# A change to a kernel

A Trainium2 kernel in Tile. Each change is traced through the code before it is run; then its result is given, and at the end why.

## The inputs

From the reference program:

~~~python
D_MODEL = 1024
BATCH = 1
SEQ = 1024
DEPTH = 1
A_WIDTH = D_MODEL // 2
A_HEAD = 64
A_HEADS = A_WIDTH // A_HEAD
A_DECAY_RANK = 64
A_ICLR_RANK = 64
A_GATE_RANK = 128
GN_EPS = 64e-5
B_WIDTH = D_MODEL // 2
B_BLOCKS = 8
B_BLOCK = B_WIDTH // B_BLOCKS
CONV_WIDTH = 4
LRU_C = 8.0
IN_COLS = 3 * A_WIDTH + 2 * B_WIDTH + 2 * D_MODEL
N_GROUPS = 4
EXPERTS_PER_GROUP = 8
N_EXPERTS = N_GROUPS * EXPERTS_PER_GROUP
TOP_K = 2
D_EXPERT = 256
EPS = 1e-6
kernel_name = 'hybrid_rwkv7_rglru_hmoe_adaln'
~~~

The reference program's inputs, by name, type and shape:

~~~text
x: float32 [1, 1024, 1024]
c: float32 [1, 1024]
w_ada: float32 [1, 1024, 6144]
b_ada: float32 [1, 6144]
g_mix: float32 [1, 1024]
w_in: float32 [1, 1024, 4608]
mu_rkv: float32 [1, 1536]
mu_wag: float32 [1, 3, 1024]
w0: float32 [1, 512]
w1: float32 [1, 1024, 64]
w2: float32 [1, 64, 512]
a0: float32 [1, 512]
a1: float32 [1, 1024, 64]
a2: float32 [1, 64, 512]
g1: float32 [1, 1024, 128]
g2: float32 [1, 128, 512]
k_k: float32 [1, 512]
k_a: float32 [1, 512]
r_k: float32 [1, 8, 64]
lnx_g: float32 [1, 512]
lnx_b: float32 [1, 512]
conv_w: float32 [1, 4, 1, 512]
conv_b: float32 [1, 512]
w_rgate: float32 [1, 8, 64, 64]
b_rgate: float32 [1, 512]
w_igate: float32 [1, 8, 64, 64]
b_igate: float32 [1, 512]
lam: float32 [1, 512]
p_a: float32 [1, 512, 1024]
p_b: float32 [1, 512, 1024]
w_out: float32 [1, 1024, 1024]
g_ffn: float32 [1, 1024]
w_rg: float32 [1, 1024, 4]
b_rg: float32 [1, 4]
w_re: float32 [1, 1024, 32]
b_re: float32 [1, 32]
w1e: float32 [1, 32, 1024, 256]
w3e: float32 [1, 32, 1024, 256]
w2e: float32 [1, 32, 256, 1024]
g_final: float32 [1024]
w_ada_f: float32 [1024, 2048]
b_ada_f: float32 [2048]
~~~

## The kernel

This version passes the check below. Parts that the changes do not touch are left out, as marked.

~~~python
import math
from contextlib import ExitStack
import numpy as np
import concourse.bass as bass
import concourse.tile as tile
from concourse import mybir
F32 = mybir.dt.float32
F32R = mybir.dt.float32r
BF = mybir.dt.bfloat16
I32 = mybir.dt.int32
AF = mybir.ActivationFunctionType
OP = mybir.AluOpType
AX = mybir.AxisListType
PSUM = bass.MemoryType.PSUM
DRAM = bass.MemoryType.DRAM
NRAW = 8
C0 = math.exp(-0.5)
EPS = 1e-6
# ... lines 19 to 25 stand in the diff
    VOFF[_n] = (_o, _w)
    _o += _w
NV = _o
def layout(inp):
    f = {k: np.asarray(v) for k, v in inp.items()}
    cols = lambda v: np.ascontiguousarray(v.reshape(-1, 128).T)
    mu = f["mu_rkv"][0]
    parts = {
        "mu_r": cols(mu[:512]), "mu_k": cols(mu[512:1024]), "mu_v": cols(mu[1024:]),
        "mu_wag": cols(f["mu_wag"][0].reshape(-1)),
        "w0": cols(f["w0"][0]), "a0": cols(f["a0"][0]), "k_k": cols(f["k_k"][0]),
        "k_a": cols(f["k_a"][0]), "r_k": cols(f["r_k"][0].reshape(-1)),
# ... lines 38 to 45 stand in the diff
    out = {}
    out["vec"] = np.concatenate([parts[n] for n, _ in VEC], axis=1)
# ... lines 48 to 65 stand in the diff
    w13 = np.concatenate([f["w1e"][0].reshape(32, 8, 128, 256), f["w3e"][0].reshape(32, 8, 128, 256)], axis=3)
    w13 = w13.transpose(0, 2, 1, 3).reshape(32, 128, 4096)
    w2e = f["w2e"][0].reshape(32, 2, 128, 1024).transpose(0, 2, 1, 3).reshape(32, 128, 2048)
    out["we"] = np.concatenate([w13, w2e], axis=2)
    return {k: np.ascontiguousarray(v) for k, v in out.items()}
class Stop(Exception):
    pass
def build(tc, A, out, dump=None, stop=None):
    with ExitStack() as top:
        try:
            _build(tc, A, out, dump or {}, stop, top)
        except Stop:
            pass
def _build(tc, A, out, dump, stop, top):
    nc = tc.nc
    V, S, T, P, Y = nc.vector, nc.scalar, nc.tensor, nc.gpsimd, nc.sync
    def dmp(name, ap, idx=slice(None)):
        if name in dump:
            Y.dma_start(dump[name][idx], ap)
    def pool(name, bufs, space=None, side=None):
        kw = {} if space is None else dict(space=space)
        if side is not None:
            kw["side"] = side
        return tc.tile_pool(name=name, bufs=bufs, reuse_waits="tile", **kw)
    const = top.enter_context(pool("const", 1))
    front = top.enter_context(ExitStack())
    wpool = front.enter_context(pool("wpool", 2))
    psum = front.enter_context(pool("psum", 1, PSUM))
    dram = top.enter_context(tc.tile_pool(name="dram", bufs=2, space=DRAM))
    vec = const.tile([128, NV], F32, name="vec")
    Y.dma_start(vec, A["vec"])
    def col(name, i):
        o, w = VOFF[name]
        return vec[:, o + i:o + i + 1]
    def cols(name):
        o, w = VOFF[name]
        return vec[:, o:o + w]
    rel = const.tile([128, 128], F32, name="rel")
    P.iota(rel, pattern=[[1, 128]], base=0, channel_multiplier=-1, allow_small_or_imprecise_dtypes=True)
    ident = const.tile([128, 128], F32, name="ident")
    V.tensor_scalar(ident, rel, 0.0, None, op0=OP.is_equal)
# ... lines 107 to 136 left out
    P.iota(xinit, pattern=[[-4, 8], [1, 32]], base=0, channel_multiplier=0,
           allow_small_or_imprecise_dtypes=True)
    V.tensor_scalar(xinit, xinit, qcol, 0.0, op0=OP.subtract, op1=OP.is_equal)
    epsc = const.tile([128, 4], F32, name="epsc")
    V.memset(epsc[:, 0:1], EPS)
    V.memset(epsc[:, 1:2], 1.0)
    V.memset(epsc[:, 2:3], -1.0)
# ... lines 144 to 148 left out
        V.tensor_scalar(yi, x.bitcast(I32), 1, None, op0=OP.arith_shift_right)
# ... lines 150 to 155 left out
    der = const.tile([128, 80], F32, name="der")
    dcol = {}
    dn = [0]
    def derive(name, n):
        dcol[name] = der[:, dn[0]:dn[0] + n]
        dn[0] += n
        return dcol[name]
    V.tensor_scalar(derive("om_rkv", 12), vec[:, VOFF["mu_r"][0]:VOFF["mu_r"][0] + 12], -1.0, 1.0,
                    op0=OP.mult, op1=OP.add)
    V.tensor_scalar(derive("om_wag", 24), cols("mu_wag"), -1.0, 1.0, op0=OP.mult, op1=OP.add)
    V.tensor_scalar(derive("w0h", 4), cols("w0"), 0.5, None, op0=OP.mult)
    V.tensor_scalar(derive("a0h", 4), cols("a0"), 0.5, None, op0=OP.mult)
    V.tensor_scalar(derive("nkk", 4), cols("k_k"), -1.0, None, op0=OP.mult)
    V.tensor_scalar(derive("kkh", 4), cols("k_k"), 0.5, None, op0=OP.mult)
    V.tensor_scalar(derive("brh", 4), cols("b_r"), 0.5, None, op0=OP.mult)
    V.tensor_scalar(derive("bih", 4), cols("b_i"), 0.5, None, op0=OP.mult)
    V.tensor_scalar(derive("kah", 4), cols("k_a"), 0.5, None, op0=OP.mult)
    V.tensor_scalar(derive("kam", 4), cols("k_a"), -0.5, 1.0, op0=OP.mult, op1=OP.add)
    hpool = front.enter_context(pool("hpool", 1))
    hh = [hpool.tile([128, 1024], F32R, name=f"hh{k}") for k in range(8)]
    hl = [hpool.tile([128, 1024], F32R, name=f"hl{k}") for k in range(8)]
    def split_w(raw, pl, bufs=2):
        n = raw.shape[1]
        h = pl.tile([128, 512], F32R, name="wh", bufs=bufs)
        l = pl.tile([128, 512], F32R, name="wl", bufs=bufs)
# ... lines 181 to 214 stand in the diff
        S.activation(sq, xT[:, k], AF.Square)
        for hf in range(2):
            T.matmul(ssp[hf], ones, sq[:, hf * 512:hf * 512 + 512], start=(k == 0), stop=(k == 7))
    rstd = p0.tile([128, 1024], F32, name="rstd")
    for hf in range(2):
# ... lines 220 to 243 stand in the diff
        V.tensor_scalar(xT[:, k], xT[:, k], G1[:, k:k + 1], modc[:, 0, k:k + 1], op0=OP.mult, op1=OP.add)
        S.copy(hh[k], xT[:, k])
        V.tensor_sub(hl[k], xT[:, k], hh[k].bitcast(F32))
        dmp("h", xT[:, k], (slice(None), k))
    def proj(chunks, hf, ps):
        n = 8
        for k in range(n):
            wh, wl = chunks[k // 4]
            o = (k % 4) * 128
            sl = slice(hf * 512, hf * 512 + 512)
            T.matmul(ps, wh[:, o:o + 128], hh[k][:, sl], start=(k == 0), stop=False)
            T.matmul(ps, wh[:, o:o + 128], hl[k][:, sl], start=False, stop=False)
            T.matmul(ps, wl[:, o:o + 128], hh[k][:, sl], start=False, stop=(k == n - 1))
    def load_block(src, pl=wpool, nr=2, nb=2):
        ch = []
        for i in range(2):
            raw = pl.tile([128, 512], F32, name="wr", bufs=nr)
            Y.dma_start(raw, src[:, i * 512:i * 512 + 512])
            ch.append(split_w(raw, pl, nb))
        return ch
    def pj():
        return psum.tile([128, 512], F32, name="pj", bufs=1)
    banks = iter(("pj", "pg", "aq0", "aq1", "tp", "u1", "u2", "st"))
# ... lines 267 to 272 left out
    for k in range(8):
        for b in range(2):
            for n in range(2):
                wh, wl = lw[b, n, k // 4]
                o = (k % 4) * 128
                for hf in range(2):
                    ps, sl = lps[b, n, hf], slice(hf * 512, hf * 512 + 512)
                    T.matmul(ps, wh[:, o:o + 128], hh[k][:, sl], start=(k == 0), stop=False)
                    T.matmul(ps, wh[:, o:o + 128], hl[k][:, sl], start=False, stop=False)
                    T.matmul(ps, wl[:, o:o + 128], hh[k][:, sl], start=False, stop=(k == 7))
    p0s.close()
    gp = front.enter_context(pool("gp", 2))
    wfil = front.enter_context(pool("wfil", 2))
# ... lines 286 to 297 left out
    for b, dst in ((0, twa), (1, sg)):
        for hf in range(2):
# ... lines 300 to 304 left out
    S.activation(sg, sg, AF.Tanh, scale=0.5)
    V.tensor_scalar(sg, sg, 0.5, 0.5, op0=OP.mult, op1=OP.add)
# ... lines 307 to 310 left out
    yad = dram.tile([4, 128, 1024], F32, name="yad", bufs=1)
# ... lines 312 to 318 left out
    def rkv_block(blk, mu_name, p, om):
        mu = col(mu_name, p)
        dst = full.tile([128, 1024], F32, name=mu_name[-1] + "s", bufs=2 if mu_name == "mu_v" else 1)
        ch = load_block(A["win"][blk])
        cc = None
        for hf in range(2):
# ... lines 325 to 334 left out
    def inv_bcast(pss, eps):
# ... lines 336 to 339 left out
        for j in range(4):
            for h in range(2):
                T.matmul(pin[64 * h:64 * h + 64, j], inv[:, 2 * j + h:2 * j + h + 1].to_broadcast([128, 64]),
                         ident, start=True, stop=True)
# ... lines 344 to 356 left out
    def rwkv_prepare(pd, hf):
        p, wl2, ks, rs, vs = (pd[n] for n in ("p", "wl2", "ks", "rs", "vs"))
        tsl = slice(hf * 512, hf * 512 + 512)
        ps = pj()
# ... lines 361 to 368 left out
        S.activation(EP, u, AF.Exp, scale=-C0)
        S.activation(u, u, AF.Exp, scale=C0)
# ... lines 371 to 373 left out
        ps = pj()
        T.matmul(ps, wl2[64:128], twa[64:128, tsl], start=True, stop=True)
        tha = tmp.tile([128, 512], F32, name="tha")
        S.activation(tha, ps, AF.Tanh, scale=0.5, bias=dcol["a0h"][:, p:p + 1])
# ... lines 378 to 393 left out
        S.activation(tha, tha, AF.Identity, scale=dcol["kah"][:, p:p + 1], bias=dcol["kam"][:, p:p + 1])
# ... lines 395 to 403 left out
        pab = [psum.tile([128, 512], F32, name=f"aq{h}") for h in range(2)]
        for J in range(4):
            for h in range(2):
                hs = slice(64 * h, 64 * h + 64)
# ... lines 408 to 423 left out
        X = unit.tile([128, 8, 32], F32, name="X")
# ... lines 425 to 440 left out
    def unit_pre(q, J):
        hf, d2, AR, BT, KT, BH, KH, XB = (q[n] for n in ("hf", "d2", "AR", "BT", "KT", "BH", "KH", "XB"))
# ... lines 443 to 445 left out
        for h in range(2):
            hs = slice(64 * h, 64 * h + 64)
# ... lines 448 to 458 left out
        ptp = psum.tile([128, 4, 128], F32, name="tp")
# ... lines 460 to 497 left out
    def unit_steps(q, J, pre):
# ... lines 499 to 503 left out
        bank = psum.tile([128, 512], F32, name="st")
        pst = bank[:, 0:256].rearrange("p (c v) -> p c v", c=4)
        py = bank[:, 256:384]
# ... lines 507 to 513 left out
        for c in range(4):
            for h in range(2):
                hs = slice(64 * h, 64 * h + 64)
                T.matmul(pst[hs, c], Ms[hs, c], St[hs], start=False, stop=True, skip_group_check=True)
# ... lines 518 to 523 left out
            for h in range(2):
                hs = slice(64 * h, 64 * h + 64)
                T.matmul(py[hs, 32 * c:32 * c + 32], St[hs], RQ[hs, 32 * c:32 * c + 32], start=False, stop=True,
                         skip_group_check=True)
            St = Sn
        S.copy(q["yt"][:, J * 128:J * 128 + 128], py)
        pd["St"] = St
    def rwkv_finish(q):
        pd, hf, rk, yt = (q[n] for n in ("pd", "hf", "rk", "yt"))
        p, vs, g2 = pd["p"], pd["vs"], pd["g2"]
        tsl = slice(hf * 512, hf * 512 + 512)
        dmp("wkv", yt, (p, slice(None), tsl))
        yo = tmp.tile([128, 512], F32, name="u")
        S.activation(yo, yt, AF.Square)
# ... lines 538 to 541 left out
        V.scalar_tensor_tensor(yt, yt, col("lnx_g", p), pin.rearrange("p j t -> p (j t)"), op0=OP.mult, op1=OP.mult)
        pb = psum.tile([128, 512], F32, name="u1")
        T.matmul(pb, bo, rk, start=True, stop=True)
        V.tensor_mul(rk, pb, vs[:, tsl])
        V.scalar_tensor_tensor(yo, yt, col("lnx_b", p), rk, op0=OP.add, op1=OP.add)
        pg = psum.tile([128, 512], F32, name="u2")
        T.matmul(pg, g2, sg[:, tsl], start=True, stop=True)
        V.tensor_mul(yo, yo, pg)
        Y.dma_start(yad[p][:, tsl], yo)
        dmp("y_a", yo, (p, slice(None), tsl))
    gd = dram.tile([16, 128, 1024], F32, name="gd", bufs=1)
    gch = {}
    def gate_half(n, bank="pg"):
        g, hf = divmod(n, 2)
        if hf == 0:
# ... lines 557 to 593 stand in the diff
            fn(a)
            n -= 1
    def flush(n):
        while len(pend) > n:
            q, J, pre = pend.pop(0)
            unit_steps(q, J, pre)
            if J == 3:
                rwkv_finish(q)
# ... lines 602 to 608 left out
    prepare(0)
    for i in range(8):
        prepare(i + 1)
        for J in range(4):
            pend.append((Q[i], J, unit_pre(Q[i], J)))
            filler(-(-len(fill) // (32 - 4 * i - J)))
            flush(1)
# ... lines 616 to 621 stand in the diff
    Y.dma_start(wr, A["wr"])
    br = back.tile([128, 36], F32, name="br")
    Y.dma_start(br, A["br"][None, :].to_broadcast([128, 36]))
    MODS = ("gt1", "sh2", "sc2", "gt2")
# ... lines 626 to 632 stand in the diff
    yas = ExitStack()
    yap = yas.enter_context(pool("yap", 1, side="right"))
# ... lines 635 to 738 stand in the diff
    def pj3():
        return psum.tile([128, 512], F32, name="pj", bufs=4)
    rp = top.enter_context(pool("rp", 1))
    mg = p3.enter_context(pool("mg", 1))
    mh = [mg.tile([128, 1024], F32R, name=f"mh{d}") for d in range(8)]
# ... lines 744 to 789 stand in the diff
    lg, le = LG[:, :, 0:4], LG[:, :, 4:36].rearrange("p j (g e) -> p j g e", g=4)
    sm = rp.tile([128, 6, 8], F32, name="sm")
    OH = rp.tile([128, 2, 8, 4, 8], F32, name="OH")
    OHf = OH.rearrange("p a j g e -> p a j (g e)")
    Mb = rp.tile([128, 8, 32], BF, name="Mb")
    wts = rp.tile([128, 2, 8], F32, name="wts")
    ramp = rp.tile([128, 8], F32, name="ramp")
    P.iota(ramp, pattern=[[-1, 8]], base=8, channel_multiplier=0, allow_small_or_imprecise_dtypes=True)
    def choose(pl, j0, j1):
        nj = j1 - j0
        J = slice(j0, j1)
        f = lambda shape, name: pl.tile([128, nj] + shape, F32, name=f"{name}{nj}", bufs=1)
        def first_max(src, n, mx, oh, scr):
            V.tensor_reduce(mx, src, axis=AX.X, op=OP.max)
            V.tensor_tensor(scr, src, mx[:, :, None].to_broadcast([128, nj, n]), op=OP.is_equal)
            V.tensor_mul(scr, scr, ramp[:, None, 0:n].to_broadcast([128, nj, n]))
            V.tensor_reduce(sm[:, 5, J], scr, axis=AX.X, op=OP.max)
            V.tensor_tensor(oh, scr, sm[:, 5, J][:, :, None].to_broadcast([128, nj, n]), op=OP.is_equal)
# ... lines 808 to 811 left out
        ogb = og[:, :, :, None].to_broadcast([128, nj, 4, 8])
        V.tensor_mul(big, le[:, J], ogb)
        V.tensor_sub(s4, lg[:, J], sm[:, 0, J][:, :, None].to_broadcast([128, nj, 4]))
        S.activation(s4, s4, AF.Exp)
        V.tensor_reduce(ls, big.rearrange("p j g e -> p j e g"), axis=AX.X, op=OP.add)
# ... lines 817 to 819 left out
        for a, o in ((0, o1), (1, o2)):
            V.tensor_mul(OH[:, a, J], o[:, :, None, :].to_broadcast([128, nj, 4, 8]), ogb)
        V.tensor_add(Mb[:, J], OHf[:, 0, J], OHf[:, 1, J])
        V.tensor_reduce(sm[:, 1, J], s4, axis=AX.X, op=OP.add)
        V.tensor_sub(sm[:, 4, J], sm[:, 3, J], sm[:, 2, J])
        S.activation(sm[:, 4, J], sm[:, 4, J], AF.Exp)
        V.scalar_tensor_tensor(sm[:, 1, J], sm[:, 4, J], 1.0, sm[:, 1, J], op0=OP.add, op1=OP.mult)
        V.reciprocal(wts[:, 0, J], sm[:, 1, J])
        V.tensor_mul(wts[:, 1, J], wts[:, 0, J], sm[:, 4, J])
    def inv_rms(pl, s2, tag):
# ... lines 830 to 832 left out
        S.activation(q, s, AF.Sqrt, scale=1.0 / 1024, bias=epsc[:, 0:1])
# ... lines 834 to 837 left out
        V.scalar_tensor_tensor(y, t, 1.5, y, op0=OP.add, op1=OP.mult)
        return y
    with pool("xt", 1) as xt:
# ... lines 841 to 849 left out
        x1 = back.tile([128, 8, 1024], F32, name="x1")
        for t in range(8):
            Y.dma_start(x1[:, t], A["x"][t * 128:t * 128 + 128, :])
        for hf in range(2):
            sl = slice(hf * 512, hf * 512 + 512)
            for t in range(8):
# ... lines 856 to 872 left out
                pl = psum.tile([36, 128], F32, name="pl")
                for i in range(2):
# ... lines 875 to 877 left out
                    pt = psum.tile([128, 4, 128], F32, name="pt", bufs=2)
# ... lines 879 to 904 left out
    NT = NT0 + NX
# ... lines 906 to 908 left out
    with pool("psumr", 1, PSUM) as psum, pool("ro", 1, side="right") as ro:
# ... lines 910 to 917 left out
        lo = iota([128, 2], "lo", [[1, 2]], 1, 2)
        hi = iota([128, 8], "hi", [[256, 8]], 0, 0)
# ... lines 920 to 922 left out
        V.tensor_scalar(tri, rel, 0.0, None, op0=OP.is_gt)
# ... lines 924 to 947 left out
        T.matmul(pr, tri, Mb, start=True, stop=False, skip_group_check=True)
# ... lines 949 to 959 left out
        V.tensor_scalar(cmp, krow[E, 0], c(0), None, op0=OP.is_gt)
        V.tensor_reduce(c(1), cmp, axis=AX.X, op=OP.add)
        ohp = f([32, 32], "ohp")
        V.tensor_scalar(ohp, iot[E, 0:32], c(1), None, op0=OP.is_equal)
        rows = psum.tile([128, 4, 32], F32, name="rows")
        T.matmul(rows[:, 3], ecol[E].to_broadcast([32, 128]), ohp, start=True, stop=True)
        V.tensor_copy(ordi[:, 0:32], rows[:, 3])
        V.tensor_scalar(c(2), c(1), float(NB), None, op0=OP.is_lt)
        V.tensor_scalar(c(3), c(1), float(NB + N1), None, op0=OP.is_lt)
        V.tensor_scalar(c(4), c(1), float(NB), float(NF), op0=OP.min, op1=OP.add)
# ... lines 970 to 973 left out
        V.tensor_scalar(c(6), c(5), 0.5, 128.0, op0=OP.max, op1=OP.mult)
        c128 = f([32, 8], "c128")
        V.tensor_scalar(c128, mul[E], ncol, None, op0=OP.is_lt)
        V.tensor_reduce(c(7), c128, axis=AX.X, op=OP.add)
        V.tensor_sub(c(7), c(7), c(5))
        V.tensor_tensor(c(8), ncol, c(6), op=OP.is_gt)
# ... lines 980 to 997 left out
        V.tensor_reduce(rk, ov, axis=AX.X, op=OP.add)
# ... lines 999 to 1011 left out
        V.tensor_reduce(rk, ov, axis=AX.X, op=OP.add)
# ... lines 1013 to 1015 left out
        bt = lambda ap: ap.to_broadcast([128, 2, 8, NT])
# ... lines 1017 to 1019 left out
        pi = psum.tile([128, NT], F32, name="pi")
# ... lines 1021 to 1027 left out
        V.tensor_scalar(li, pi, 0.0, 4096.0, op0=OP.is_equal, op1=OP.mult)
        V.scalar_tensor_tensor(sidx, pi, -1.0, li, op0=OP.add, op1=OP.add)
        V.tensor_scalar(gidx, sidx, 1, None, op0=OP.arith_shift_right)
# ... lines 1031 to 1048 left out
    with pool("psume", 1, PSUM) as psum, pool("ew", 1) as ew, pool("ex", 2) as ex:
# ... lines 1050 to 1053 left out
        def expert(src, tiles):
            W = []
            for c in range(3):
                raw = ew.tile([128, 2048], F32, name="w", bufs=NRAW)
                Y.dma_start(raw, src[:, c * 2048:c * 2048 + 2048])
                h = ew.tile([128, 2048], F32R, name="wh", bufs=3)
                l = ew.tile([128, 2048], F32R, name="wl", bufs=3)
                for i in range(2):
                    sl = slice(i * 1024, i * 1024 + 1024)
# ... lines 1063 to 1065 left out
            for ti, m in tiles:
# ... lines 1067 to 1074 left out
                for i in range(2):
                    pt = psum.tile([128, 4, 128], F32, name="pt", bufs=3)
                    for k in range(4):
                        T.transpose(pt[:, k, R], xg[R, (4 * i + k) * 128:(4 * i + k) * 128 + 128], ident[R, R])
                    sl = slice(4 * i, 4 * i + 4)
# ... lines 1080 to 1091 left out
                pt = psum.tile([128, 4, 128], F32, name="pt", bufs=3)
# ... lines 1093 to 1096 left out
                S.copy(eh[:, :, R], pt[:, 0:2, R])
                V.tensor_sub(el[:, :, R], pt[:, 0:2, R], eh[:, :, R].bitcast(F32))
                yt = ex.tile([128, 1024], F32, name="yt")
                h, l = W[2]
                for hf in range(2):
                    sl = slice(hf * 512, hf * 512 + 512)
                    py_ = psum.tile([128, 512], F32, name="py", bufs=3)
# ... lines 1104 to 1108 left out
                    V.tensor_mul(yt[R, sl], py_[R], mrow["gt2"][R, sl])
                P.indirect_dma_start(out=yd, out_offset=bass.IndirectOffsetOnAxis(ap=sidx[R, ti:ti + 1], axis=0),
                                     in_=yt[R], in_offset=None, bounds_check=2047, oob_is_err=False)
        def chosen(i, tiles):
            r = nc.values_load(ordi[0:1, i:i + 1], engines=(mybir.EngineType.SP,), min_val=0, max_val=31)
            expert(A["we"][bass.ds(r, 1)].rearrange("e p n -> p (e n)"), tiles)
# ... lines 1115 to 1117 left out
        for e in range(NF):
            expert(A["we"][e], [(e, 128)])
# ... lines 1120 to 1123 left out
        for p in range(NB, NB + N1):
            order.append(p)
# ... lines 1126 to 1128 left out
        cnt = nc.values_load(ordi[0:1, 32 + NX:33 + NX], min_val=0, max_val=NX)
        def nest(o):
            if o < NX:
                with tc.If(cnt > o):
                    chosen(32 + o, [(NT0 + o, 128)])
                    nest(o + 1)
        nest(0)
    with pool("fin", 3) as fin, pool("fc", 1) as fc:
# ... lines 1137 to 1143 stand in the diff
        dmp("m_shf", shf)
        dmp("m_scf", scf)
        for t in range(8):
            xa = x1[:, t]
            yy = fin.tile([128, 2, 1024], F32, name="yy")
            Y.dma_start(yy.rearrange("p a d -> p (a d)"),
                        yd[t * 256:t * 256 + 256, :].rearrange("(p a) d -> p (a d)", a=2))
            ss = fin.tile([128, 2], F32, name="ssf")
            for hf in range(2):
                sl = slice(hf * 512, hf * 512 + 512)
                for a in range(2):
                    V.scalar_tensor_tensor(xa[:, sl], yy[:, a, sl], wts[:, a, t:t + 1], xa[:, sl], op0=OP.mult,
                                           op1=OP.add)
                S.activation(yy[:, 0, sl], xa[:, sl], AF.Square, accum_out=ss[:, hf:hf + 1])
            dmp("x2", xa, t)
            y = inv_rms(fin, ss, "rf")
            V.scalar_tensor_tensor(xa, xa, y, scf, op0=OP.mult, op1=OP.mult)
            P.tensor_add(xa, xa, shf)
            Y.dma_start(out[t * 128:t * 128 + 128, :], xa)
def kernel(**inputs):
# ... lines 1164 to 1167 left out
    A = {}
    feed = {}
    for n, a in arrays.items():
        feed["in_" + n] = a
        A[n] = nc.dram_tensor("in_" + n, a.shape, mybir.dt.from_np(a.dtype), kind="ExternalInput").ap()
    out = nc.dram_tensor("out_0_dram", (1024, 1024), F32, kind="ExternalOutput").ap()
    with tile.TileContext(nc) as tc:
        build(tc, A, out)
    r = run_bass_kernel_spmd(nc, [feed], core_ids=[0])
    return np.asarray(r.results[0]["out_0_dram"]).reshape(1, 1024, 1024)
~~~

## The check

Each version is built for the chip and then run in the instruction-level simulator with its race detector on. The run must end, and the outputs must be finite and agree with the reference within bounds. A version can fail by a data race, a semaphore race, a deadlock, NaN or inf, wrong values, a read of memory that it has not written, or a refusal by the build. The simulator fills memory that was never written with NaN and refuses most reads of bytes that still belong to an earlier tile. Tile gives a tile its slot at its first write; tiles of one tag take their slots in the order in which the code first writes them, while other ready work may be reordered; a deadlock over slots is found when the kernel is built. The race detector takes semaphore waits and drains, with what follows from them, as order. Queue order serves between TensorE's matmuls and transposes, except in the row-tile case below; on another engine it does not order a compute instruction's write after an earlier compute instruction's read, whatever the distance. It also counts as data races, when nothing orders them, two engines on one PSUM bank and 32-partition quadrant, reads included; two matmuls from different row tiles of one tiling mode into one bank and quadrant; and two Pool instructions in which different Q7 cores both read or both write the same 16 partitions, the cores being counted from each operand's start partition. A wait on an engine's compute instruction covers its earlier compute instructions. Most reads of SBUF or PSUM bytes last written under another tensor's name are refused, padding included.

## Change 1, to the kernel above

~~~diff
--- before.py
+++ after.py
@@ -19,7 +19,7 @@
 GN_EPS = 64e-5
 VEC = [("mu_r", 4), ("mu_k", 4), ("mu_v", 4), ("mu_wag", 24), ("w0", 4), ("a0", 4), ("k_k", 4),
        ("k_a", 4), ("r_k", 4), ("lnx_g", 4), ("lnx_b", 4), ("conv_w", 16), ("conv_b", 4),
-       ("b_r", 4), ("b_i", 4), ("lam", 4), ("g_mix", 8), ("b_sh1", 8), ("b_sc1", 8), ("c", 8)]
+       ("b_r", 4), ("b_i", 4), ("lam", 4), ("g_mix", 8), ("b_mod", 64)]
 VOFF = {}
 _o = 0
 for _n, _w in VEC:
@@ -38,8 +38,7 @@
         "lnx_g": cols(f["lnx_g"][0]), "lnx_b": cols(f["lnx_b"][0]),
         "conv_w": cols(f["conv_w"][0].reshape(-1)), "conv_b": cols(f["conv_b"][0]),
         "b_r": cols(f["b_rgate"][0]), "b_i": cols(f["b_igate"][0]), "lam": cols(f["lam"][0]),
-        "g_mix": cols(f["g_mix"][0]), "b_sh1": cols(f["b_ada"][0][:1024]),
-        "b_sc1": cols(f["b_ada"][0][1024:2048]), "c": cols(f["c"][0]),
+        "g_mix": cols(f["g_mix"][0]), "b_mod": cols(np.concatenate([f["b_ada"][0], f["b_ada_f"]])),
     }
     kmaj = lambda w: w.reshape(-1, 128, w.shape[1]).transpose(1, 0, 2)
     blk = lambda w: kmaj(w).reshape(128, w.shape[0] // 128, -1, 128).transpose(2, 0, 1, 3)
@@ -48,18 +47,17 @@
     x = f["x"][0]
     out["x"] = x
     out["xT"] = x.T.reshape(8, 128, 1024).transpose(1, 0, 2)
-    out["w_ada"] = f["w_ada"][0]
-    out["w_ada_f"] = f["w_ada_f"]
+    out["c"] = f["c"]
+    out["wada"] = np.concatenate([f["w_ada"][0].T, f["w_ada_f"].T]).reshape(64, 128, 1024)
     out["win"] = blk(f["w_in"][0]).reshape(36, 128, 1024)
     lora = np.concatenate([f["w1"][0], f["a1"][0], f["g1"][0]], axis=1)
     out["lora"] = blk(lora).reshape(2, 128, 1024)
     out["wl2"] = np.concatenate([f["w2"][0], f["a2"][0]], axis=0)
     out["g2"] = f["g2"][0]
     wg = np.stack([f["w_rgate"][0], f["w_igate"][0]])
-    out["wg"] = wg.reshape(2, 4, 128, 64).transpose(2, 0, 1, 3)
+    out["wg"] = wg.reshape(2, 4, 128, 64).transpose(2, 1, 0, 3)
     out["pab"] = np.stack([blk(f["p_a"][0]).reshape(8, 128, 512), blk(f["p_b"][0]).reshape(8, 128, 512)])
     out["wout"] = kmaj(f["w_out"][0])
-    out["brow"] = np.concatenate([f["b_ada"][0][2048:], f["b_ada_f"]]).reshape(24, 256)
     out["grow"] = np.stack([f["g_ffn"][0], f["g_final"]])
     out["wr"] = kmaj(np.concatenate([f["w_rg"][0], f["w_re"][0]], axis=1))
     out["br"] = np.concatenate([f["b_rg"][0], f["b_re"][0]])
@@ -181,34 +179,23 @@
         S.copy(h[:, :n], raw)
         V.tensor_sub(l[:, :n], raw, h[:, :n].bitcast(F32))
         return h, l
+    cpool = front.enter_context(pool("cpool", 1))
+    cb = cpool.tile([128, 1024], F32, name="cb")
+    ccol = cpool.tile([128, 64], F32, name="ccol")
+    def cond_col(pl, i, bufs):
+        wa = pl.tile([128, 1024], F32, name="wa", bufs=bufs)
+        Y.dma_start(wa, A["wada"][i])
+        V.scalar_tensor_tensor(wa, wa, 1.0, cb, op0=OP.mult, op1=OP.mult, accum_out=ccol[:, i:i + 1])
     p0s = front.enter_context(ExitStack())
     p0 = p0s.enter_context(pool("p0", 1))
     xT = p0.tile([128, 8, 1024], F32, name="xT")
+    crow = p0.tile([128, 1024], F32, name="crow")
+    Y.dma_start(crow, A["c"].to_broadcast([128, 1024]))
     for k in range(8):
         Y.dma_start(xT[:, k], A["xT"][:, k])
-    lw = {}
-    for b in range(2):
-        for i in range(2):
-            raw = p0.tile([128, 512], F32, name="lraw", bufs=2)
-            Y.dma_start(raw, A["lora"][b, :, i * 512:i * 512 + 512])
-            for n, base in ((0, dcol["om_wag"]), (1, cols("mu_wag"))):
-                t = p0.tile([128, 512], F32, name="lmix", bufs=2)
-                for kk in range(4):
-                    k = i * 4 + kk
-                    for (lo, hi, j) in (((0, 64, 0), (64, 128, 1)) if b == 0 else ((0, 128, 2),)):
-                        V.tensor_scalar(t[:, kk * 128 + lo:kk * 128 + hi], raw[:, kk * 128 + lo:kk * 128 + hi],
-                                        base[:, j * 8 + k:j * 8 + k + 1], None, op0=OP.mult)
-                lwh = p0.tile([128, 512], F32R, name=f"lwh{b}{i}{n}")
-                lwl = p0.tile([128, 512], F32R, name=f"lwl{b}{i}{n}")
-                S.copy(lwh, t)
-                V.tensor_sub(lwl, t, lwh.bitcast(F32))
-                lw[b, n, i] = (lwh, lwl)
-    cs = p0.tile([128, 8], F32, name="cs")
-    S.activation(cs, cols("c"), AF.Tanh, scale=0.5)
-    V.tensor_scalar(cs, cs, 0.5, 0.5, op0=OP.mult, op1=OP.add)
-    V.tensor_mul(cs, cs, cols("c"))
-    crep = const.tile([128, 8, 32], F32, name="crep")
-    V.tensor_copy(crep, cs[:, :, None].to_broadcast([128, 8, 32]))
+    S.activation(cb, crow, AF.Tanh, scale=0.5)
+    V.tensor_scalar(cb, cb, 0.5, 0.5, op0=OP.mult, op1=OP.add)
+    V.tensor_mul(cb, cb, crow)
     ssp = [psum.tile([128, 512], F32, name=n_, bufs=1) for n_ in ("pj", "pg")]
     for k in range(8):
         sq = p0.tile([128, 1024], F32, name="sq", bufs=2)
@@ -220,24 +207,28 @@
         S.activation(rstd[:, hf * 512:hf * 512 + 512], ssp[hf], AF.Sqrt, scale=1.0 / 1024,
                      bias=epsc[:, 0:1])
     V.reciprocal(rstd, rstd)
+    lw = {}
+    for b in range(2):
+        for i in range(2):
+            raw = p0.tile([128, 512], F32, name="lraw", bufs=2)
+            Y.dma_start(raw, A["lora"][b, :, i * 512:i * 512 + 512])
+            for n, base in ((0, dcol["om_wag"]), (1, cols("mu_wag"))):
+                t = p0.tile([128, 512], F32, name="lmix", bufs=2)
+                for (lo, hi, j) in (((0, 64, 0), (64, 128, 1)) if b == 0 else ((0, 128, 2),)):
+                    kc = lambda ap: ap.rearrange("p (k c) -> p k c", k=4)[:, :, lo:hi]
+                    P.tensor_mul(kc(t), kc(raw), base[:, j * 8 + 4 * i:j * 8 + 4 * i + 4, None]
+                                 .to_broadcast([128, 4, hi - lo]))
+                lwh = p0.tile([128, 512], F32R, name=f"lwh{b}{i}{n}")
+                lwl = p0.tile([128, 512], F32R, name=f"lwl{b}{i}{n}")
+                S.copy(lwh, t)
+                V.tensor_sub(lwl, t, lwh.bitcast(F32))
+                lw[b, n, i] = (lwh, lwl)
     for k in range(8):
-        V.tensor_mul(xT[:, k], xT[:, k], rstd)
-    pm = psum.tile([128, 512], F32, name="aq0")
-    for k in range(8):
-        wa = p0.tile([128, 2048], F32, name="wa", bufs=3)
-        Y.dma_start(wa, A["w_ada"][k * 128:k * 128 + 128, 0:2048])
-        for q in range(4):
-            T.matmul(pm[32 * q:32 * q + 32, :], crep[:, k, :], wa[:, q * 512:q * 512 + 512],
-                     start=(k == 0), stop=(k == 7))
-    rows = p0.tile([128, 512], F32, name="rows")
-    S.copy(rows, pm)
-    pt = psum.tile([128, 4, 128], F32, name="tp")
-    for j in range(4):
-        T.transpose(pt[:, j], rows[:, 128 * j:128 * j + 128], ident)
+        P.tensor_mul(xT[:, k], xT[:, k], rstd)
+    for i in range(16):
+        cond_col(p0, i, 4)
     modc = const.tile([128, 2, 8], F32, name="modc")
-    V.tensor_add(modc.rearrange("p a (q j) -> p (a q) j", j=4),
-                 pt[:, :, 0:128:32].rearrange("p j q -> p q j"),
-                 vec[:, VOFF["b_sh1"][0]:VOFF["b_sh1"][0] + 16].rearrange("p (q j) -> p q j", j=4))
+    V.tensor_add(modc.rearrange("p a k -> p (a k)"), ccol[:, 0:16], cols("b_mod")[:, 0:16])
     G1 = const.tile([128, 8], F32, name="G1")
     V.scalar_tensor_tensor(G1, modc[:, 1], 1.0, cols("g_mix"), op0=OP.add, op1=OP.mult)
     for k in range(8):
@@ -557,37 +548,50 @@
             gch[g] = load_block(A["win"][20 + g], wfil, 1)
         ps = psum.tile([128, 512], F32, name=bank)
         proj(gch[g], hf, ps)
-        gt = gp.tile([128, 512], F32, name="gt", bufs=1)
+        gt = gp.tile([128, 512], F32, name="gt")
         S.activation(gt, ps, AF.Tanh, scale=0.5)
         Y.dma_start(gd[g][:, hf * 512:hf * 512 + 512], gt)
-    md = dram.tile([24, 256], F32, name="md", bufs=1)
-    brow = gp.tile([24, 256], F32, name="brow", bufs=1)
-    Y.dma_start(brow, A["brow"])
-    def cond_rows(c):
-        wa = gp.tile([128, 8, 256], F32, name="wa", bufs=1)
-        w, o = (A["w_ada"], 2048 + c * 256) if c < 16 else (A["w_ada_f"], (c - 16) * 256)
-        Y.dma_start(wa, w[:, o:o + 256].rearrange("(k p) n -> p k n", p=128))
-        pm = psum.tile([128, 64], F32, name="pg")
-        for k in range(8):
-            for q in range(4):
-                T.matmul(pm[32 * q:32 * q + 32, :], crep[:, k, :], wa[:, k, q * 64:q * 64 + 64],
-                         start=(k == 0), stop=False)
-        for q in range(4):
-            T.matmul(pm[32 * q:32 * q + 32, :], ident[0:24, c:c + 1].to_broadcast([24, 32]),
-                     brow[:, q * 64:q * 64 + 64], start=False, stop=True)
-        bt = gp.tile([128, 64], F32, name="bt")
-        S.copy(bt, pm)
-        Y.dma_start(md[c].rearrange("(q n) -> q n", q=4), bt[0:128:32])
+    GK = math.sqrt(2.0 / math.pi)
+    xcd = dram.tile([4, 128, 1024], F32, name="xcd", bufs=1)
+    ggd = dram.tile([4, 128, 1024], F32, name="ggd", bufs=1)
+    cr = gp.tile([128, 4, 4], F32, name="cr", bufs=1)
+    def lru_half(n):
+        b, kind, hf = n // 4, n // 2 % 2, n % 2
+        if hf == 0:
+            gch["b"] = load_block(A["win"][12 + 4 * kind + b], wfil, 1)
+        ps = psum.tile([128, 512], F32, name="pg")
+        proj(gch["b"], hf, ps)
+        t = gp.tile([128, 512], F32, name="gt")
+        if kind == 0:
+            cw = lambda j: col("conv_w", j * 4 + b)
+            S.activation(t, ps, AF.Identity, scale=cw(3), bias=col("conv_b", b))
+            for s_ in range(1, 4):
+                V.scalar_tensor_tensor(t[:, s_:512], ps[:, 0:512 - s_], cw(3 - s_), t[:, s_:512],
+                                       op0=OP.mult, op1=OP.add)
+            if hf == 0:
+                V.tensor_copy(cr[:, b, 0:3], ps[:, 509:512])
+            else:
+                for s_ in range(1, 4):
+                    V.scalar_tensor_tensor(t[:, 0:s_], cr[:, b, 3 - s_:3], cw(3 - s_), t[:, 0:s_],
+                                           op0=OP.mult, op1=OP.add)
+        else:
+            S.activation(t, ps, AF.Square)
+            S.activation(t, t, AF.Identity, scale=0.044715, bias=epsc[:, 1:2])
+            V.tensor_mul(t, t, ps)
+            S.activation(t, t, AF.Tanh, scale=GK)
+            V.scalar_tensor_tensor(t, t, 1.0, ps, op0=OP.add, op1=OP.mult)
+        Y.dma_start((xcd, ggd)[kind][b][:, hf * 512:hf * 512 + 512], t)
     Q = {}
     PD = {}
     pend = []
     fill = []
-    NG = 28
-    for n in range(max(NG, 24)):
-        if n < NG:
-            fill.append((gate_half, n))
-        if n < 24:
-            fill.append((cond_rows, n))
+    NG = 30
+    halves = [(lru_half, n) for n in range(16)] + [(gate_half, n) for n in range(NG)]
+    fill = []
+    for n in range(48):
+        if n < len(halves):
+            fill.append(halves[n])
+        fill.append((lambda i: cond_col(gp, i, 1), 16 + n))
     def filler(n):
         while n and fill:
             fn, a = fill.pop(0)
@@ -616,6 +620,13 @@
     flush(0)
     if stop == "rwkv":
         raise Stop
+    md = dram.tile([48, 128], F32, name="md", bufs=1)
+    V.tensor_add(ccol[:, 16:64], ccol[:, 16:64], cols("b_mod")[:, 16:64])
+    pm = psum.tile([48, 128], F32, name="tp")
+    T.transpose(pm, ccol[:, 16:64], ident)
+    mrows = gp.tile([48, 128], F32, name="mrows", bufs=1)
+    S.copy(mrows, pm)
+    Y.dma_start(md, mrows)
     rw.close()
     back = top.enter_context(pool("back", 1, side="right"))
     wr = back.tile([128, 8, 36], F32, name="wr_")
@@ -626,7 +637,7 @@
     mrow = {}
     LG = back.tile([128, 8, 36], F32, name="LG")
     def load_row(dst, i):
-        Y.dma_start(dst, md[4 * i:4 * i + 4].rearrange("(o a) b -> o (a b)", o=1).to_broadcast([128, 1024]))
+        Y.dma_start(dst, md[8 * i:8 * i + 8].rearrange("(o a) b -> o (a b)", o=1).to_broadcast([128, 1024]))
     ybs = back.tile([128, 8, 1024], F32R, name="x1")
     yh = [None] * 4 + [ybs[:, k] for k in range(4)]
     yl = [None] * 4 + [ybs[:, 4 + k] for k in range(4)]
@@ -635,104 +646,8 @@
     for k in range(4):
         yh[k] = yap.tile([128, 1024], F32R, name=f"yh{k}")
         yl[k] = yap.tile([128, 1024], F32R, name=f"yl{k}")
-    with ExitStack() as gs_:
-        gl = gs_.enter_context(pool("gl", 1))
-        for k in range(4):
-            for hf in range(2):
-                sl = slice(hf * 512, hf * 512 + 512)
-                raw = gl.tile([128, 512], F32, name="wr", bufs=2)
-                Y.dma_start(raw, yad[k][:, sl])
-                S.copy(yh[k][:, sl], raw)
-                P.tensor_sub(yl[k][:, sl], raw, yh[k][:, sl].bitcast(F32))
-        wbds = [gl.tile([128, 2, 128], F32, name=f"wbd{i}") for i in range(2)]
-        for t in wbds:
-            P.memset(t, 0.0)
-        sp = gl.tile([128, 6, 4], F32, name="sp")
-        lam = cols("lam")
-        V.tensor_scalar(sp[:, 0], lam, -1.0, None, op0=OP.mult)
-        V.tensor_tensor(sp[:, 1], sp[:, 0], lam, op=OP.max)
-        S.activation(sp[:, 1], sp[:, 1], AF.Exp, scale=-1.0)
-        V.tensor_scalar(sp[:, 2], sp[:, 1], 2.0, None, op0=OP.add)
-        V.reciprocal(sp[:, 2], sp[:, 2])
-        V.tensor_mul(sp[:, 2], sp[:, 2], sp[:, 1])
-        V.tensor_mul(sp[:, 3], sp[:, 2], sp[:, 2])
-        V.memset(sp[:, 4], 1.0 / 19)
-        for i in range(8, -1, -1):
-            V.tensor_mul(sp[:, 4], sp[:, 4], sp[:, 3])
-            V.tensor_scalar(sp[:, 4], sp[:, 4], 1.0 / (2 * i + 1), None, op0=OP.add)
-        V.tensor_mul(sp[:, 4], sp[:, 4], sp[:, 2])
-        V.tensor_scalar(sp[:, 0], sp[:, 0], 0.0, None, op0=OP.max)
-        V.scalar_tensor_tensor(sp[:, 5], sp[:, 4], 2.0, sp[:, 0], op0=OP.mult, op1=OP.add)
-        V.tensor_scalar(sp[:, 5], sp[:, 5], 2.0, None, op0=OP.mult)
-        GK = math.sqrt(2.0 / math.pi)
-        for b in range(4):
-            cw = lambda j: col("conv_w", j * 4 + b)
-            wbd = wbds[b % 2]
-            Y.dma_start(wbd[0:64, :, 0:64], A["wg"][0:64, :, b])
-            Y.dma_start(wbd[64:128, :, 64:128], A["wg"][64:128, :, b])
-            cr = gl.tile([128, 4], F32, name="cr", bufs=2)
-            half = lambda name, bufs=2: gl.tile([128, 512], F32, name=name, bufs=bufs)
-            ch = load_block(A["win"][12 + b])
-            X = []
-            for hf in range(2):
-                ps = psum.tile([128, 512], F32, name=f"aq{hf}")
-                proj(ch, hf, ps)
-                xc = half("xc")
-                S.activation(xc, ps, AF.Identity, scale=cw(3), bias=col("conv_b", b))
-                for s_ in range(1, 4):
-                    V.scalar_tensor_tensor(xc[:, s_:512], ps[:, 0:512 - s_], cw(3 - s_), xc[:, s_:512],
-                                           op0=OP.mult, op1=OP.add)
-                if hf == 0:
-                    V.tensor_copy(cr[:, 0:3], ps[:, 509:512])
-                else:
-                    for s_ in range(1, 4):
-                        V.scalar_tensor_tensor(xc[:, 0:s_], cr[:, 3 - s_:3], cw(3 - s_), xc[:, 0:s_],
-                                               op0=OP.mult, op1=OP.add)
-                dmp("xc", xc, (b, slice(None), slice(hf * 512, hf * 512 + 512)))
-                X.append(xc)
-            ch = load_block(A["win"][16 + b])
-            G = []
-            for hf in range(2):
-                ps = psum.tile([128, 512], F32, name=("pj", "tp")[hf], bufs=1)
-                proj(ch, hf, ps)
-                gg = half("gg")
-                q2 = half("q2", 1)
-                S.activation(q2, ps, AF.Square)
-                S.activation(q2, q2, AF.Identity, scale=0.044715, bias=epsc[:, 1:2])
-                V.tensor_mul(q2, q2, ps)
-                S.activation(q2, q2, AF.Tanh, scale=GK)
-                V.scalar_tensor_tensor(gg, q2, 1.0, ps, op0=OP.add, op1=OP.mult)
-                G.append(gg)
-            prev = None
-            for hf in range(2):
-                sl = slice(hf * 512, hf * 512 + 512)
-                xc, gg = X[hf], G[hf]
-                gr, gi = half("gr"), half("gi")
-                for i, (dst, bias) in enumerate(((gr, "brh"), (gi, "bih"))):
-                    pg = psum.tile([128, 512], F32, name=f"u{i + 1}")
-                    T.matmul(pg, wbd[:, i], xc, start=True, stop=True)
-                    S.activation(dst, pg, AF.Tanh, scale=0.5, bias=dcol[bias][:, b:b + 1])
-                S.activation(gr, gr, AF.Tanh, scale=sp[:, 5, b:b + 1], bias=sp[:, 5, b:b + 1])
-                rc = half("rc")
-                S.activation(rc, gr, AF.Identity, bias=epsc[:, 1:2])
-                V.reciprocal(rc, rc)
-                S.activation(gr, gr, AF.Sqrt)
-                P.tensor_mul(gr, gr, rc)
-                V.scalar_tensor_tensor(gi, gi, 1.0, xc, op0=OP.add, op1=OP.mult)
-                V.tensor_mul(gr, gr, gi)
-                S.activation(rc, rc, AF.Identity, scale=2.0, bias=epsc[:, 2:3])
-                hs_ = half("hs")
-                V.tensor_tensor_scan(hs_, rc, gr, prev[:, 511:512] if hf else 0.0, op0=OP.mult, op1=OP.add)
-                prev = hs_
-                dmp("lru", hs_, (b, slice(None), sl))
-                V.scalar_tensor_tensor(gg, hs_, 0.5, gg, op0=OP.mult, op1=OP.mult)
-                dmp("y_b", gg, (b, slice(None), sl))
-                S.copy(yh[4 + b][:, sl], gg)
-                P.tensor_sub(yl[4 + b][:, sl], gg, yh[4 + b][:, sl].bitcast(F32))
-        for n in range(NG, 32):
-            gate_half(n, ("pg", "st")[n % 2])
-    if stop == "lru":
-        raise Stop
+    for n in range(NG, 32):
+        gate_half(n, ("pg", "st")[n % 2])
     front.close()
     p3 = top.enter_context(ExitStack())
     psum = p3.enter_context(pool("psum3", 1, PSUM))
@@ -744,46 +659,113 @@
     mpt = {(d, hf): mg.tile([128, 512], F32, name=f"ml{d}{hf}") for d in range(8) for hf in range(2)}
     ml = {}
     wos = ExitStack()
-    with pool("wp2", 2) as wpool, pool("mt", 2) as mt:
-        for i in range(2):
-            for d in range(8):
-                raw = wpool.tile([128, 512], F32, name="wr", bufs=2)
-                Y.dma_start(raw, A["pab"][i, d])
-                wh, wl = split_w(raw, wpool)
-                for hf in range(2):
-                    sl = slice(hf * 512, hf * 512 + 512)
-                    ps = pj3()
-                    for k in range(4):
-                        o = k * 128
-                        T.matmul(ps, wh[:, o:o + 128], yh[4 * i + k][:, sl], start=(k == 0), stop=False)
-                        T.matmul(ps, wh[:, o:o + 128], yl[4 * i + k][:, sl], start=False, stop=False)
-                        T.matmul(ps, wl[:, o:o + 128], yh[4 * i + k][:, sl], start=False, stop=(k == 3))
-                    g = mt.tile([128, 512], F32, name="g", bufs=4)
-                    Y.dma_start(g, gd[8 * i + d][:, sl])
-                    if i == 0:
-                        V.scalar_tensor_tensor(mpt[d, hf], g, 1.0, ps, op0=OP.add, op1=OP.mult)
-                    else:
-                        V.scalar_tensor_tensor(g, g, 1.0, ps, op0=OP.add, op1=OP.mult)
-                        P.tensor_add(g, g, mpt[d, hf])
-                        S.activation(mh[d][:, sl], g, AF.Copy, scale=0.5)
-                        ml[d, hf] = mg.tile([128, 512], F32R, name=f"ml{d}{hf}")
-                        V.scalar_tensor_tensor(ml[d, hf], g, 0.5, mh[d][:, sl].bitcast(F32), op0=OP.mult,
-                                               op1=OP.subtract)
-                        dmp("merged", g, (d, slice(None), sl))
-                if i == 1:
-                    for kk in (2 * d, 2 * d + 1):
-                        hf, k = divmod(kk, 8)
-                        raw = wo.tile([128, 512], F32, name="wr", bufs=2)
-                        Y.dma_start(raw, A["wout"][:, k, hf * 512:hf * 512 + 512])
-                        h = wo.tile([128, 512], F32R, name=f"oh{k}{hf}")
-                        l = wo.tile([128, 512], F32R, name=f"ol{k}{hf}")
-                        S.copy(h, raw)
-                        V.tensor_sub(l, raw, h.bitcast(F32))
-                        oh_[k, hf], ol_[k, hf] = h, l
+    m2 = ExitStack()
+    wpool, mt = m2.enter_context(pool("wp2", 2)), m2.enter_context(pool("mt", 2))
+    gs_ = ExitStack()
+    gl = gs_.enter_context(pool("gl", 1))
+    half = lambda name, bufs=2: gl.tile([128, 512], F32, name=name, bufs=bufs)
+    for hf in range(2):
+        for k in range(4):
+            sl = slice(hf * 512, hf * 512 + 512)
+            raw = half("wr")
+            Y.dma_start(raw, yad[k][:, sl])
+            S.copy(yh[k][:, sl], raw)
+            V.tensor_sub(yl[k][:, sl], raw, yh[k][:, sl].bitcast(F32))
+    wbd = gl.tile([128, 4, 2, 128], F32, name="wbd")
+    P.memset(wbd, 0.0)
+    Y.dma_start(wbd[0:64, :, :, 0:64], A["wg"][0:64])
+    Y.dma_start(wbd[64:128, :, :, 64:128], A["wg"][64:128])
+    sp = gl.tile([128, 6, 4], F32, name="sp")
+    lam = cols("lam")
+    V.tensor_scalar(sp[:, 0], lam, -1.0, None, op0=OP.mult)
+    V.tensor_tensor(sp[:, 1], sp[:, 0], lam, op=OP.max)
+    S.activation(sp[:, 1], sp[:, 1], AF.Exp, scale=-1.0)
+    V.tensor_scalar(sp[:, 2], sp[:, 1], 2.0, None, op0=OP.add)
+    V.reciprocal(sp[:, 2], sp[:, 2])
+    V.tensor_mul(sp[:, 2], sp[:, 2], sp[:, 1])
+    V.tensor_mul(sp[:, 3], sp[:, 2], sp[:, 2])
+    V.memset(sp[:, 4], 1.0 / 19)
+    for i in range(8, -1, -1):
+        V.tensor_mul(sp[:, 4], sp[:, 4], sp[:, 3])
+        V.tensor_scalar(sp[:, 4], sp[:, 4], 1.0 / (2 * i + 1), None, op0=OP.add)
+    V.tensor_mul(sp[:, 4], sp[:, 4], sp[:, 2])
+    V.tensor_scalar(sp[:, 0], sp[:, 0], 0.0, None, op0=OP.max)
+    V.scalar_tensor_tensor(sp[:, 5], sp[:, 4], 2.0, sp[:, 0], op0=OP.mult, op1=OP.add)
+    V.tensor_scalar(sp[:, 5], sp[:, 5], 2.0, None, op0=OP.mult)
+    prev = {}
+    def lru(b, hf):
+        sl = slice(hf * 512, hf * 512 + 512)
+        xc, gg = half("xc"), half("gg")
+        Y.dma_start(xc, xcd[b][:, sl])
+        Y.dma_start(gg, ggd[b][:, sl])
+        dmp("xc", xc, (b, slice(None), sl))
+        gr, gi = half("gr"), half("gi")
+        for i, (dst, bias) in enumerate(((gr, "brh"), (gi, "bih"))):
+            pg = psum.tile([128, 512], F32, name="pt", bufs=2)
+            T.matmul(pg, wbd[:, b, i], xc, start=True, stop=True)
+            S.activation(dst, pg, AF.Tanh, scale=0.5, bias=dcol[bias][:, b:b + 1])
+        S.activation(gr, gr, AF.Tanh, scale=sp[:, 5, b:b + 1], bias=sp[:, 5, b:b + 1])
+        rc = half("rc")
+        S.activation(rc, gr, AF.Identity, bias=epsc[:, 1:2])
+        V.reciprocal(rc, rc)
+        S.activation(gr, gr, AF.Sqrt)
+        P.tensor_mul(gr, gr, rc)
+        V.scalar_tensor_tensor(gi, gi, 1.0, xc, op0=OP.add, op1=OP.mult)
+        V.tensor_mul(gr, gr, gi)
+        S.activation(rc, rc, AF.Identity, scale=2.0, bias=epsc[:, 2:3])
+        hs_ = half("hs")
+        V.tensor_tensor_scan(hs_, rc, gr, prev[b][:, 511:512] if hf else 0.0, op0=OP.mult, op1=OP.add)
+        prev[b] = hs_
+        dmp("lru", hs_, (b, slice(None), sl))
+        V.scalar_tensor_tensor(gg, hs_, 0.5, gg, op0=OP.mult, op1=OP.mult)
+        dmp("y_b", gg, (b, slice(None), sl))
+        S.copy(yh[4 + b][:, sl], gg)
+        P.tensor_sub(yl[4 + b][:, sl], gg, yh[4 + b][:, sl].bitcast(F32))
+    def merge(i, d):
+        raw = wpool.tile([128, 512], F32, name="wr", bufs=2)
+        Y.dma_start(raw, A["pab"][i, d])
+        wh, wl = split_w(raw, wpool)
+        for hf in range(2):
+            sl = slice(hf * 512, hf * 512 + 512)
+            ps = pj3()
+            for k in range(4):
+                o = k * 128
+                T.matmul(ps, wh[:, o:o + 128], yh[4 * i + k][:, sl], start=(k == 0), stop=False)
+                T.matmul(ps, wh[:, o:o + 128], yl[4 * i + k][:, sl], start=False, stop=False)
+                T.matmul(ps, wl[:, o:o + 128], yh[4 * i + k][:, sl], start=False, stop=(k == 3))
+            g = mt.tile([128, 512], F32, name="g", bufs=4)
+            Y.dma_start(g, gd[8 * i + d][:, sl])
             if i == 0:
-                yas.close()
-                wo = wos.enter_context(pool("wo", 1, side="right"))
-                oh_, ol_ = {}, {}
+                V.scalar_tensor_tensor(mpt[d, hf], g, 1.0, ps, op0=OP.add, op1=OP.mult)
+            else:
+                V.scalar_tensor_tensor(g, g, 1.0, ps, op0=OP.add, op1=OP.mult)
+                P.tensor_add(g, g, mpt[d, hf])
+                S.activation(mh[d][:, sl], g, AF.Copy, scale=0.5)
+                ml[d, hf] = mg.tile([128, 512], F32R, name=f"ml{d}{hf}")
+                V.scalar_tensor_tensor(ml[d, hf], g, 0.5, mh[d][:, sl].bitcast(F32), op0=OP.mult,
+                                       op1=OP.subtract)
+                dmp("merged", g, (d, slice(None), sl))
+    for n in range(8):
+        lru(n // 2, n % 2)
+        merge(0, n)
+    gs_.close()
+    yas.close()
+    if stop == "lru":
+        raise Stop
+    wo = wos.enter_context(pool("wo", 1, side="right"))
+    oh_, ol_ = {}, {}
+    for d in range(8):
+        merge(1, d)
+        for kk in (2 * d, 2 * d + 1):
+            hf, k = divmod(kk, 8)
+            raw = wo.tile([128, 512], F32, name="wr", bufs=2)
+            Y.dma_start(raw, A["wout"][:, k, hf * 512:hf * 512 + 512])
+            h = wo.tile([128, 512], F32R, name=f"oh{k}{hf}")
+            l = wo.tile([128, 512], F32R, name=f"ol{k}{hf}")
+            S.copy(h, raw)
+            V.tensor_sub(l, raw, h.bitcast(F32))
+            oh_[k, hf], ol_[k, hf] = h, l
+    m2.close()
     if stop == "merged":
         raise Stop
     h2d = dram.tile([1024, 1024], F32, name="h2d", bufs=1)
@@ -1137,7 +1119,7 @@
         fr = [fc.tile([128, 1024], F32, name=f"fr{i}") for i in range(2)]
         gf = fc.tile([128, 1024], F32, name="gf")
         for i in range(2):
-            Y.dma_start(fr[i], md[16 + 4 * i:20 + 4 * i].rearrange("(o a) b -> o (a b)", o=1).to_broadcast([128, 1024]))
+            Y.dma_start(fr[i], md[32 + 8 * i:40 + 8 * i].rearrange("(o a) b -> o (a b)", o=1).to_broadcast([128, 1024]))
         Y.dma_start(gf, A["grow"][1:2].to_broadcast([128, 1024]))
         shf, scf = fr
         V.scalar_tensor_tensor(scf, scf, 1.0, gf, op0=OP.add, op1=OP.mult)
~~~

### Trace

1. The hunks, in order.
 - VEC and `parts`: `b_sh1`, `b_sc1` and `c` give way to `b_mod` with 64 columns.
 - Layout: new `c` and `wada` (64,128,1024); `wg` is permuted to (128,4,2,64); `brow` goes.
 - Setup: `cpool` (`cb`, `ccol`), `cond_col` and `crow` are added; `crep`, `pm`, `rows` and `pt` go; the lora mix and the `rstd` multiply move to Pool.
 - Fillers: `gt` has two buffers; `lru_half` writes DRAM `xcd` and `ggd` through bank "pg"; `cond_rows` becomes `cond_col`.
 - After `flush(0)`: `md` becomes [48,128] through a transpose in tag "tp"; `load_row` takes 8 rows.
 - LRU: the second half moves after `front.close()`, using `gl`, tag "pt" and `merge`; `fr` reads `md[32..48]`.

2. Does the new conditioning compute the same numbers? `w_ada[0].T` has 6144 rows and `w_ada_f.T` has 2048, so 8192 rows make 64 blocks of 128. In block i, row p holds the weights of output 128i+p. `cond_col` multiplies by `cb` along the free axis and sums into `ccol[:, i]`. `cols(...)` puts bias 128i+p in column i, row p, which agrees. `cb` is tanh(c/2), then times 0.5 plus 0.5, then times `crow`, which is silu(c). `A["c"]` is (1,1024), broadcast to 128 partitions as `grow[1:2]` is. For i=0..7 `modc[:,0]` is the shift and for 8..15 `modc[:,1]` is the scale, as `G1` uses them. One question is whether `accum_out` with `op1=OP.mult` sums or multiplies. The printed lines give no other accumulator on this instruction and the Trainium skill does not say; a sum is the reading that the code needs, and a small doubt remains.

3. Are all 64 columns of `ccol` written before use? `for i in range(16)` writes 0..15 ahead of `modc`. The fill loop runs 48 times and appends `16 + n`, so 16..63. `fill` holds 16+30+48 = 94 entries. The first call pops ceil(94/32)=3. At i=7, J=3 the divisor is 1, so everything left is popped. `tensor_add(ccol[:, 16:64], ...)` follows `flush(0)`. No unwritten column is read.

4. Is the `md` row arithmetic right? The transpose takes [128,48] to [48,128] with the full 128-row `ident`, so row j is block 16+j. `load_row(i)` takes 8i..8i+7: gt1 starts at block 16 = 2048/128, and gt2 ends at block 47. The final rows 32..39 and 40..47 are blocks 48..63, the f part. The DRAM pool belongs to `top`, so `md` outlives `front`. This closes.

5. `lru_half` by hand. n=0 gives b=0, kind 0, hf 0 and block 12; n=3 gives kind 1, hf 1 and block 16 reused; n=10 gives b=2, kind 1, hf 0 and block 18; n=15 gives b=3, kind 1, hf 1 and block 19. Each even n loads two chunks into the two `wh` and `wl` slots of `wfil`, and the previous pair was read by the projection just before. Gates start at n=0 after all 16, so `gch["b"]` is never needed across a gate load. NG=30 is even, so gates 30 and 31 load g=15 themselves before `front.close()`. No slot cycle appears.

6. Does `cr` carry the right tail, and does "pg" clash? hf 0 writes `cr[:, b, 0:3]` from ps 509:512. hf 1 reads `3-s_:3`, at most 0:3, so the unwritten fourth column is not touched. The Scalar read and the Vector reads of `ps` share a bank. The Vector steps consume `t`, which Scalar wrote first, so they cannot overlap; the PSUM page of the Trainium skill counts even two reads in one bank and quadrant as a collision. In kind 1 the chain Square, Identity, mul, Tanh, stt goes through `t` too. The next projection must wait for release of the single "pg" slot. No collision follows.

7. Are the Pool operands legal? `P.tensor_mul(kc(t), kc(raw), ...)` views [128,4,64] or [128,4,128], all in SBUF at partition 0. For b=0 the ranges 0:64 and 64:128 cover `t` entirely; for b=1 one range does. Column j*8+4i+kk equals the old j*8+k. `xT` times `rstd` is in SBUF as well. GPSIMD cannot reach PSUM by the Trainium skill's PSUM page, and none of these operands is there.

8. Is `wbd` right? `wg` indexed (partition, b, kind, col) suits `wbd[128,4,2,128]`; the memset covers the whole tile and both DMAs write after it in tracked order. `wbd[:, b, i]` is block diagonal with 64+64 partitions, as before. `xc` and `gg` reads come from `xcd[b]` and `ggd[b]`, whose eight halves each were all written by the fillers.

9. Does the interleaving read anything early? `yh[0..3]` is filled for both halves before the first `lru`. `merge(0,n)` uses only k=0..3. `merge(1,d)` begins after lru(3,1), when `yh[4..7]` is complete. `prev[b]` for hf 1 is the preceding `hs` tile, and `hs` has two slots. In merge(1,d) Pool reads `mpt[d,hf]` before the first write of `ml[d,hf]` in the same tag, and that Vector write needs `mh` made from the sum, so the slot can be released.

10. Pool nesting: `gl` sits above `wp2` and `mt` and closes first; `yap` is on the right and closes before `wo` opens there; `m2` closes last. `lru` looks `psum` up when called, after the rebinding, so "pt" is in `psum3`. That tag is already used there with two buffers of one bank.

11. Space in KiB. Front phase p0: `wa` falls from 24 to 16, `rows` loses 2, `crow` adds 4, and `cpool` adds 4.25 while `crep` loses 1, so it shrinks. RWKV phase: gp's printed tiles go from 11776 to 8768 bytes, `cpool` adds 4352, `crep` loses 1024, `vec` adds 160, net +480 bytes; that total lies in left-out lines. New LRU phase: mg 64, wp2 12, mt 8, gl about 32.1, yap 32, set against the second merge's mg 64, wp2 12, mt 8, wo 68, with the same `back`: 148.1 against 152. It fits where that one did.

12. Weighing. No race, unwritten read or slot cycle follows from the printed lines. The riskiest new access is the `ccol` accumulation read by `modc` and the transpose, closed by the 64 writes counted in step 3. What remains is the reduction kind of `accum_out` and 480 bytes in the RWKV phase. The forecast is a pass.

Verdict before the run: it passes the check (chance of passing: 80 in 100).

### Result

The version passed the check.

## Why change 1 passed

A near version deadlocked:

~~~text
DeadlockException: Deadlock detected!
Tile x1_8985 (needed by I-8986, InstDMACopy from kernel.py::834) is waiting for a slot of tag 'x1' (without tag= or offset=, a tile's tag is its name) of pool 'back' (bufs=1); all of that tag's slots are held by x1_7787.
Tile gg_8239 (needed by I-8241, InstDMACopy from kernel.py::700) is waiting for a slot of tag 'gg' (without tag= or offset=, a tile's tag is its name) of pool 'gl' (bufs=2); all of that tag's slots are held by gg_8111, gg_8175.
[cut]
~~~

From that version to this one:

~~~diff
--- before.py
+++ after.py
@@ -56,5 +56,5 @@
     out["g2"] = f["g2"][0]
     wg = np.stack([f["w_rgate"][0], f["w_igate"][0]])
-    out["wg"] = wg.reshape(2, 4, 128, 64).transpose(2, 0, 1, 3)
+    out["wg"] = wg.reshape(2, 4, 128, 64).transpose(2, 1, 0, 3)
     out["pab"] = np.stack([blk(f["p_a"][0]).reshape(8, 128, 512), blk(f["p_b"][0]).reshape(8, 128, 512)])
     out["wout"] = kmaj(f["w_out"][0])
@@ -674,6 +674,6 @@
     wbd = gl.tile([128, 4, 2, 128], F32, name="wbd")
     P.memset(wbd, 0.0)
-    Y.dma_start(wbd[0:64, :, :, 0:64], A["wg"][0:64].rearrange("p i b n -> p b i n"))
-    Y.dma_start(wbd[64:128, :, :, 64:128], A["wg"][64:128].rearrange("p i b n -> p b i n"))
+    Y.dma_start(wbd[0:64, :, :, 0:64], A["wg"][0:64])
+    Y.dma_start(wbd[64:128, :, :, 64:128], A["wg"][64:128])
     sp = gl.tile([128, 6, 4], F32, name="sp")
     lam = cols("lam")
@@ -747,5 +747,5 @@
                 dmp("merged", g, (d, slice(None), sl))
     for n in range(8):
-        lru(n % 4, n // 4)
+        lru(n // 2, n % 2)
         merge(0, n)
     gs_.close()
~~~

The place most likely to break is the `hs` tag: `half("hs")` gives two slots, while `prev[b] = hs_` keeps a tile live until a later scan reads `prev[b][:, 511:512]`. Here the loop calls `lru(n // 2, n % 2)`, so the second half of block b comes in the very next call. The tile of n=0 is last read by the scan of n=1, and the tile needed at n=2 can take its slot.

The near version called `lru(n % 4, n // 4)`. Then `prev[0]` is read only at n=4 and `prev[1]` at n=5. At n=2 the scan needs a slot for a third `hs` tile, but both slots are held for those readers, which are themselves scans that write later `hs` tiles.

The message fits but, cut, does not name `hs`. `gg_8239` waits for `gg_8111` and `gg_8175`, likely the tiles of n=4, n=2 and n=3: those of n=0 and n=1 can finish, those of n=2 and n=3 wait for their scans. `x1_8985` waits for `x1_7787`, likely `ybs`, whose readers in `merge(1, d)` never come.

That a tag's tiles take slots in the code's order of first writes comes from the check's text; the message shows slots held by earlier tiles, and Tile releases a tile only after all its accesses. The build found the cycle, so no program reached a chip.

The trace in hindsight. Step 9 decided it: `prev[b]` is "the preceding `hs` tile, and `hs` has two slots". It did not count what another loop order would need, and step 12 named the `ccol` sum as the riskiest access instead.

Step 6 is false in "The Vector steps consume `t`": `V.tensor_copy(cr[:, b, 0:3], ps[:, 509:512])` neither reads nor writes `t`. Its order against the Scalar read of `ps` comes from Tile's serializing of same-bank accesses by two engines.

The recounts hold: 94 fillers, 480 bytes, 148.1 against 152 KiB. The pass settles step 2's doubt, since `accum_out` sums there, and the 480 bytes of step 11, whose total rested on left-out lines.

To carry over. When a loop that carries a tile from one call to a later one is reordered, count how many tiles of that tag are live between the write and the last read, and compare with `bufs`.
